# A change to a kernel

A Trainium2 kernel in Tile. Each change is traced through the code before it is run; then its result is given, and at the end why.

## The inputs

From the reference program:

~~~python
D_MODEL = 1024
BATCH = 1
SEQ = 512
DEPTH = 1
MEM_LEN = 256
MIX_WIDTH = D_MODEL
HGRN_WIDTH = MIX_WIDTH // 2
MLSTM_WIDTH = MIX_WIDTH - HGRN_WIDTH
HGRN_HEADS = 4
HGRN_HEAD_DIM = HGRN_WIDTH // HGRN_HEADS
MLSTM_HEADS = 4
MLSTM_HEAD_DIM = MLSTM_WIDTH // MLSTM_HEADS
CONV_WIDTH = 5
XATTN_HEADS = 4
XATTN_HEAD_DIM = D_MODEL // XATTN_HEADS
D_FF = 4 * D_MODEL
CHUNK = 64
NORM_EPS = 1e-6
MLSTM_FGATE_BIAS = 3.0
IN_SPLITS = (HGRN_WIDTH, HGRN_WIDTH, HGRN_WIDTH, HGRN_WIDTH, HGRN_WIDTH,
             MLSTM_WIDTH, MLSTM_WIDTH, MLSTM_WIDTH, MLSTM_WIDTH,
             MLSTM_HEADS, MLSTM_HEADS, MLSTM_HEADS, MLSTM_HEADS)
D_IN = 5 * HGRN_WIDTH + 4 * MLSTM_WIDTH + 4 * MLSTM_HEADS
kernel_name = "bidir_hgrn2_mlstm_hybrid_encoder"
_drawn_inputs = setup_inputs
def setup_inputs(seed: int = 0) -> dict:
    key = jax.random.key(seed)
    ks = jax.random.split(key, 20)
    def nrm(k, shape, scale):
        return jax.random.normal(k, shape, jnp.float32) * scale
    def gain(k, shape):
        return 1.0 + 0.05 * jax.random.normal(k, shape, jnp.float32)
    fgate_offset = jnp.concatenate([jnp.zeros((D_IN - 2 * MLSTM_HEADS,), jnp.float32),
                                    jnp.full((2 * MLSTM_HEADS,), MLSTM_FGATE_BIAS, jnp.float32)])
    return {
        "x": nrm(ks[0], (BATCH, SEQ, D_MODEL), 1.0),
        "mem": nrm(ks[1], (BATCH, MEM_LEN, D_MODEL), 1.0),
        "norm_mix": gain(ks[2], (DEPTH, D_MODEL)),
        "norm_xattn": gain(ks[3], (DEPTH, D_MODEL)),
        "norm_mem": gain(ks[4], (DEPTH, D_MODEL)),
        "norm_mlp": gain(ks[5], (DEPTH, D_MODEL)),
        "norm_final": gain(ks[6], (D_MODEL,)),
        "w_in": nrm(ks[7], (DEPTH, D_MODEL, D_IN), D_MODEL ** -0.5),
        "b_in": nrm(ks[8], (DEPTH, D_IN), 0.02) + fgate_offset,
        "hgrn_lb_logits": nrm(ks[9], (2, DEPTH, HGRN_WIDTH), 0.5),
        "hgrn_norm": gain(ks[10], (DEPTH, HGRN_WIDTH)),
        "mlstm_conv_w": nrm(ks[11], (DEPTH, CONV_WIDTH, 2 * MLSTM_WIDTH), CONV_WIDTH ** -0.5),
        "mlstm_conv_b": nrm(ks[12], (DEPTH, 2 * MLSTM_WIDTH), 0.02),
        "mlstm_norm": gain(ks[13], (DEPTH, MLSTM_WIDTH)),
        "w_out": nrm(ks[14], (DEPTH, MIX_WIDTH, D_MODEL), MIX_WIDTH ** -0.5),
        "w_xq": nrm(ks[15], (DEPTH, D_MODEL, D_MODEL), D_MODEL ** -0.5),
        "w_xkv": nrm(ks[16], (DEPTH, D_MODEL, 2 * D_MODEL), D_MODEL ** -0.5),
        "w_xo": nrm(ks[17], (DEPTH, D_MODEL, D_MODEL), D_MODEL ** -0.5),
        "w_up": nrm(ks[18], (DEPTH, D_MODEL, D_FF), D_MODEL ** -0.5),
        "w_down": nrm(ks[19], (DEPTH, D_FF, D_MODEL), D_FF ** -0.5),
    }
def setup_inputs(seed=0):
    import zlib
    import numpy as np
    out = dict(_drawn_inputs(seed))
    spreads = {}
    factors = {'norm_xattn': 8.0,
     'norm_mem': 8.0,
     'hgrn_norm': 2.713,
     'mlstm_conv_b': 8.0,
     'mlstm_norm': 3.136,
     'norm_mlp': 6.197}
    for name, (base, spread) in spreads.items():
        noise = np.random.default_rng([zlib.crc32(name.encode()), seed]).standard_normal(out[name].shape)
        drawn = base * np.exp(spread * noise) if base else spread * noise
        out[name] = __import__('jax').numpy.asarray(drawn.astype(out[name].dtype))
    for name, factor in factors.items():
        out[name] = (out[name] * factor).astype(out[name].dtype)
    return out
~~~

## The kernel

This version passes the check below. Parts that the changes do not touch are left out, as marked.

~~~python
from contextlib import ExitStack
import numpy as np
import concourse.bass as bass
import concourse.tile as tile
from concourse import mybir
from concourse._compat import with_exitstack
F32 = mybir.dt.float32
F32R = mybir.dt.float32r
U8 = mybir.dt.uint8
AF = mybir.ActivationFunctionType
ALU = mybir.AluOpType
AX = mybir.AxisListType
PSUM = bass.MemoryType.PSUM
P = 128
S = 512
D = 1024
M = 256
KT = D // P
NT = S // P
NH = 4
EPS = 1e-6
NEG = -1.0e30
KSCALE = float(128 ** -0.5)
XSCALE = float(256 ** -0.5)
V_XATTN, V_MEM, V_MLP = 0, 8, 16
V_Q, V_FF, V_FB, V_G = 24, 28, 32, 36
V_MQK, V_MO, V_GATE = 40, 48, 52
V_HN, V_MN = 53, 57
V_CW, V_CB, V_LB = 61, 101, 109
NV = 117
C_ID, C_MF, C_MB, C_SEL, NC1 = 0, 128, 256, 384, 392
C_INC, C_SUF, C_ISUF, C_PRE, C_ONE = 0, 128, 256, 384, 512
NC_ = NC1 + 640
LEVELS = (1, 2, 4, 8, 16, 32, 64)
def _split_order():
    def d(m, c0, n):
        return [("d", m, 0, c0 + P * i) for i in range(n)]
    def t(m, k0, c0, n=4):
        return [("t", m, k0 + 2 * i, c0) for i in range(n)]
    seq = t("in", 0, 1536)
# ... lines 41 to 54 left out
SEQ = _split_order()
SIDX = {key: i for i, key in enumerate(SEQ)}
@with_exitstack
def trunk(ctx: ExitStack, tc: tile.TileContext, x, mem, wpk, wgate, vec, cst, lmask, rmask, rows, out):
    nc = tc.nc
    sb = ctx.enter_context(tc.tile_pool(name="sb", bufs=1))
    psm = ctx.enter_context(tc.tile_pool(name="psm", bufs=4, space=PSUM))
    pss = ctx.enter_context(tc.tile_pool(name="pss", bufs=4, space=PSUM))
    v, sc, gp, pe = nc.vector, nc.scalar, nc.gpsimd, nc.tensor
    cnt = [0]
    def nm(s):
        cnt[0] += 1
        return f"{s}_{cnt[0]}"
    def T(tag, w, bufs, dt=F32):
        return sb.tile([P, w], dt, tag=tag, name=nm(tag), bufs=bufs)
    def mmb():
        return psm.tile([P, 512], F32, tag="mm", name=nm("mm"))
    def smb():
        return pss.tile([P, 512], F32, tag="sm", name=nm("sm"))
    def tiny(w):
        return sb.tile([P, w], F32, tag=f"tiny{w}", name=nm("tiny"), bufs=2 if w == 8 else 6)
    def ap(t, off, *dims):
        a = t[:, :]
        return bass.AP(a.tensor, a.offset + off, [list(a.ap[0])] + [list(d) for d in dims])
    A16 = lambda: T("as", 2560, 2)
    A4 = lambda dt=F32: T("a4", 1024, 11, dt)
    T2 = lambda: T("t2", 516, 5)
    G4 = lambda dt=F32: T("gate", 1024, 2, dt)
    VV = lambda: T("vv", 516, 8)
    XT = lambda: [T("xT", 4096, 2, F32R) for _ in range(2)]
    YT1 = lambda: T("yT", 1024, 8, F32R)
    hl = lambda t: (t[:, 0:512], t[:, 512:1024])
    cs = sb.tile([P, NC1], F32, name="cs")
    vc = sb.tile([P, NV], F32, name="vc")
    lm = sb.tile([P, len(LEVELS) * P], U8, name="lm")
    ident = cs[:, C_ID:C_ID + P]
    gmix = G4()
    xin = [A16(), A16()]
    xtile = [xin[t // 2][:, (t % 2) * 1024:(t % 2) * 1024 + 1024] for t in range(4)]
    misc = sb.tile([P, 64], F32, name="misc")
    nh = misc[:, 0:1]
    nh0 = misc[:, 1:2]
    gp.memset(nh0, -0.5)
    sc.activation(nh, nh0, AF.Copy)
    def load_x(t):
        nc.sync.dma_start(out=xtile[t], in_=x[t * P:t * P + P, :])
    load_x(0)
    nc.scalar.dma_start(out=gmix, in_=rows[0:1, :].to_broadcast([P, D]))
    nc.scalar.dma_start(out=cs, in_=cst[:, 0:NC1])
    def small_setup():
        lmf = A4()
        nc.sync.dma_start(out=vc, in_=vec)
        nc.sync.dma_start(out=lmf[:, 0:len(LEVELS) * P], in_=lmask)
        v.tensor_copy(lm, lmf[:, 0:len(LEVELS) * P])
        v.tensor_copy(selr, cs[:, C_SEL:C_SEL + 8])
        le, lr = tiny(8), tiny(8)
        lg = vc[:, V_LB:V_LB + 8]
        v.tensor_tensor(out=le, in0=lg, in1=lg, op=ALU.subtract)
        sc.activation(le, le, AF.Exp)
        v.reciprocal(lr, le)
        v.tensor_tensor(out=le, in0=le, in1=lr, op=ALU.mult)
        v.tensor_tensor(out=lb[:, 0:8], in0=le, in1=le, op=ALU.subtract)
        v.tensor_scalar(out=lb[:, 8:16], in0=lb[:, 0:8], scalar1=-1.0, scalar2=1.0, op0=ALU.mult, op1=ALU.add)
        v.tensor_scalar(out=negb, in0=vc[:, V_FF:V_FF + 8], scalar1=-1.0, scalar2=None, op0=ALU.mult)
    selr = sb.tile([P, 8], F32R, name="selr")
    lb = misc[:, 10:26]
    negb = misc[:, 2:10]
    def rstd_of(ss, w, n):
        ms = tiny(w)
        v.tensor_scalar(out=ms, in0=ss, scalar1=1.0 / n, scalar2=EPS, op0=ALU.mult, op1=ALU.add)
        r = tiny(w)
        gp.tensor_tensor(out=r, in0=ms, in1=nh.to_broadcast([P, w]), op=ALU.pow)
        return r, ms
    st_tiles, hl_tiles = {}, {}
    def load(i):
        if i >= len(SEQ) or i in st_tiles:
            return
        t = T("st", 1024, 3)
        nc.sync.dma_start(out=t, in_=wpk[i])
        st_tiles[i] = t
    def split(i):
        if i >= len(SEQ) or i in hl_tiles:
            return
        load(i)
        s = st_tiles[i]
        hi, lo = T("wh", 1024, 3, F32R), T("wl", 1024, 3, F32R)
        split_out(hi, lo, s)
        hl_tiles[i] = (hi, lo)
    def weights(key):
        i = SIDX[key]
        with tc.high_priority():
            for n in range(i, i + 3):
                split(n)
            load(i + 3)
        return hl_tiles[i]
    def split_out(dst_hi, dst_lo, src):
        sc.activation(dst_hi, src, AF.Copy)
        v.tensor_tensor(out=dst_lo, in0=src, in1=dst_hi.bitcast(F32), op=ALU.subtract)
    def mm3(ps, ah, al, bh, bl, first, last):
        pe.matmul(ps, lhsT=ah, rhs=bh, start=first, stop=False)
        pe.matmul(ps, lhsT=ah, rhs=bl, start=False, stop=False)
        pe.matmul(ps, lhsT=al, rhs=bh, start=False, stop=last)
    def xk(tiles, n=512):
        o = []
        for k in range(8):
            t = tiles[k // 4]
            b = (k % 4) * 2 * n
            o.append((t[:, b:b + n], t[:, b + n:b + 2 * n]))
        return o
    def proj_d(mat, c0, xs, n=512, count=2):
        for j in range(count):
            wh, wl = weights(("d", mat, 0, c0 + P * j))
            ps = mmb()
            for k in range(8):
                z = slice(k * P, k * P + P)
                mm3(ps[:, :n], wh[:, z], wl[:, z], xs[k][0], xs[k][1], k == 0, k == 7)
            yield ps
    def proj_t(mat, k0, c0, xs, ntile=4, mid=None, late=False):
        acc = [mmb() for _ in range(ntile)]
        def part(t, q, w):
            for k in range(2):
                kk = 2 * q + k
                xh, xl = xs[kk][0][:, t * P:t * P + P], xs[kk][1][:, t * P:t * P + P]
                z = slice(k * 512, k * 512 + 512)
                mm3(acc[t], xh, xl, w[0][:, z], w[1][:, z], kk == 0, kk == 7)
        for q in range(2 if late else 3):
            if q == 2 and mid is not None:
                mid()
            w = weights(("t", mat, k0 + 2 * q, c0))
            for t in range(ntile):
                part(t, q, w)
        tail = [(q, weights(("t", mat, k0 + 2 * q, c0))) for q in range(2 if late else 3, 4)]
        for t in range(ntile):
            for q, w in tail:
                part(t, q, w)
            yield t, acc[t]
    xT = XT()
    load(0)
# ... lines 193 to 195 left out
    load_x(3)
    junk = G4()
    for t in range(4):
        xt = xtile[t]
        ss = tiny(1)
        sc.activation(junk, xt, AF.Square, accum_out=ss)
        r, _ = rstd_of(ss, 1, D)
        for g in range(2):
            xg = xt[:, g * 512:g * 512 + 512]
            v.scalar_tensor_tensor(out=xg, in0=xg, scalar=r, in1=gmix[:, g * 512:g * 512 + 512], op0=ALU.mult, op1=ALU.mult)
            ps = smb()
            for k in range(4):
                pe.transpose(ps[:, k * P:k * P + P], xg[:, k * P:k * P + P], ident)
            p3 = ps[:, :].rearrange("p (k t) -> p k t", t=P)
            hi = ap(xT[g], t * P, [1024, 4], [1, P])
            lo = ap(xT[g], 512 + t * P, [1024, 4], [1, P])
            split_out(hi, lo, p3)
        if t == 0:
            split(0)
    small_setup()
    xs = xk(xT)
    vh = []
    def bias_row(i):
        b = T2()
        nc.sync.dma_start(out=b[:, 0:512], in_=rows[1 + i // 2:2 + i // 2, (i % 2) * 512:(i % 2) * 512 + 512].to_broadcast([P, 512]))
        return b
    bvh = bias_row(0)
    for t, ps in proj_t("in", 0, 1536, xs):
        d = VV()
        v.tensor_tensor(out=d[:, 0:512], in0=ps, in1=bvh[:, 0:512], op=ALU.add)
        vh.append(d)
    ys = [hl(YT1()) for _ in range(8)]
    def hgrn_evac(p, which, psums, st):
        for j, ps in psums:
            h = 2 * p + j
            if which == 0:
                sg = T2()
                bq = vc[:, V_Q + h:V_Q + h + 1]
                sc.activation(sg[:, 0:512], ps, AF.Sigmoid, bias=bq)
                qt = T2()
                v.scalar_tensor_tensor(out=qt[:, 0:512], in0=ps, scalar=bq, in1=sg[:, 0:512], op0=ALU.add, op1=ALU.mult)
                st[h] = {"q": qt}
            else:
                dr = which - 1
                s_ = st[h]
                if dr == 0:
                    s_["f"], s_["k"] = A4(), A4()
                z = slice(dr * 512, dr * 512 + 512)
                c = dr * 4 + h
                sg = s_["f"][:, z]
                sc.activation(sg, ps, AF.Sigmoid, bias=vc[:, V_FF + c:V_FF + c + 1])
                kk = s_["k"][:, z]
                sc.activation(kk, ps, AF.Sigmoid, bias=negb[:, c:c + 1], scale=-1.0)
                oml, lbc = lb[:, 8 + c:9 + c], lb[:, c:c + 1]
                v.tensor_scalar(out=sg, in0=sg, scalar1=oml, scalar2=lbc, op0=ALU.mult, op1=ALU.add)
                v.tensor_scalar(out=kk, in0=kk, scalar1=oml, scalar2=None, op0=ALU.mult)
    def hgrn_chain(h, s_):
        q, f, k = s_["q"], s_["f"], s_["k"]
        q2 = A4()
        v.tensor_tensor(out=q2[:, 0:512], in0=q[:, 0:512], in1=f[:, 512:1024], op=ALU.mult)
        v.tensor_tensor(out=q2[:, 512:1024], in0=q[:, 0:512], in1=f[:, 0:512], op=ALU.mult)
        A = A16()
        Adiag = ap(A, 0, [512 + P, 4], [1, P])
        kc = T2()
        v.tensor_tensor(out=kc[:, 0:512], in0=k[:, 0:512], in1=k[:, 512:1024], op=ALU.add)
        ps = smb()
        for w in range(4):
            z = slice(w * P, w * P + P)
            pe.matmul(ps[:, z], lhsT=kc[:, z], rhs=q[:, z], start=True, stop=True)
        sc.activation(Adiag, ps[:, :].rearrange("p (w t) -> p w t", t=P), AF.Copy)
        yield
        for li, L in enumerate(LEVELS):
            nb = 512 // (2 * L)
            kc = T2()
            sc.activation(kc[:, 0:512].rearrange("p (b e j) -> p b e j", e=2, j=L),
                          ap(k, 0, [2 * L, nb], [512 + L, 2], [1, L]), AF.Copy)
            ps = smb()
            for w in range(4):
                z = slice(w * P, w * P + P)
                pe.matmul(ps[:, z], lhsT=kc[:, z],
                          rhs=ap(q2, w * P, [2 * L, P // (2 * L)], [512 + L, 2], [1, L]), start=True, stop=True)
            v.copy_predicated(Adiag, lm[:, li * P:li * P + P].unsqueeze(1).to_broadcast([P, 4, P]),
                              ps[:, :].rearrange("p (w t) -> p w t", t=P))
            update(q2, k, f, L)
            yield
        ps = smb()
        for b in range(2):
            w0, w1 = slice(b * 256, b * 256 + P), slice(b * 256 + P, b * 256 + 256)
            pe.matmul(ps[:, b * 256 + P:b * 256 + 256], lhsT=k[:, w0], rhs=q2[:, 512 + b * 256 + P:512 + b * 256 + 256], start=True, stop=True)
            pe.matmul(ps[:, b * 256:b * 256 + P], lhsT=k[:, 512 + b * 256 + P:512 + b * 256 + 256], rhs=q2[:, w0], start=True, stop=True)
        sc.activation(ap(A, P, [1024 + 256, 2], [1, P]), ap(ps, P, [256, 2], [1, P]), AF.Copy)
        sc.activation(ap(A, 512, [1024 + 256, 2], [1, P]), ap(ps, 0, [256, 2], [1, P]), AF.Copy)
        update(q2, k, f, 128)
        yield
        for dr in range(2):
            ps = smb()
            for i in range(2):
                if dr == 0:
                    pe.matmul(ps[:, i * 256:i * 256 + 256], lhsT=k[:, i * P:i * P + P], rhs=q2[:, 768:1024], start=True, stop=True)
                else:
                    pe.matmul(ps[:, i * 256:i * 256 + 256], lhsT=k[:, 768 + i * P:768 + i * P + P], rhs=q2[:, 0:256], start=True, stop=True)
            dst = ap(A, 256, [512, 2], [1, 256]) if dr == 0 else ap(A, 1024, [512, 2], [1, 256])
            sc.activation(dst, ps[:, :].rearrange("p (i t) -> p i t", t=256), AF.Copy)
        yield
        ps = smb()
        for t in range(4):
            for s in range(4):
                pe.matmul(ps[:, t * P:t * P + P], lhsT=A[:, s * 512 + t * P:s * 512 + t * P + P],
                          rhs=vh[s][:, h * P:h * P + P], start=(s == 0), stop=(s == 3))
        o = T2()
        sc.activation(o[:, 0:512], ps, AF.Copy)
        yield
        yield from head_out(o, s_["gate"], V_HN + h, h)
    def update(q2, k, f, L):
        nb = 512 // (2 * L)
# ... lines 311 to 326 left out
    def head_out(o, gate, gcol, idx):
        junk = T2()
        ss = tiny(4)
        for t in range(4):
            z = slice(t * P, t * P + P)
            sc.activation(junk[:, z], o[:, z], AF.Square, accum_out=ss[:, t:t + 1])
        r, _ = rstd_of(ss, 4, P)
        v.tensor_tensor(out=o[:, 0:512].rearrange("p (t e) -> p t e", e=P),
                        in0=o[:, 0:512].rearrange("p (t e) -> p t e", e=P),
                        in1=r.unsqueeze(2).to_broadcast([P, 4, P]), op=ALU.mult)
        ps = smb()
        for t in range(4):
            z = slice(t * P, t * P + P)
            pe.transpose(ps[:, z], o[:, z], ident)
        v.scalar_tensor_tensor(out=gate, in0=ps, scalar=vc[:, gcol:gcol + 1], in1=gate, op0=ALU.mult, op1=ALU.mult)
        split_out(ys[idx][0], ys[idx][1], gate)
        yield
    ml = {}
    def gates_proj():
        gst = T("st", 1024, 3)
        nc.sync.dma_start(out=gst[:, 0:1024], in_=wgate)
        gh, gl = T("wh", 1024, 3, F32R), T("wl", 1024, 3, F32R)
        split_out(gh, gl, gst)
        ps = mmb()
        for k in range(8):
            z = slice(k * P, k * P + P)
            mm3(ps, gh[:, z], gl[:, z], xs[k][0], xs[k][1], k == 0, k == 7)
        grow = A4()
        sc.activation(grow[:, 0:512], ps, AF.Identity, bias=vc[:, V_GATE:V_GATE + 1])
        ml["grow"] = grow
    def gates_chain():
        grow = ml["grow"]
        ps = smb()
        for t in range(4):
            pe.transpose(ps[:, t * P:t * P + P], grow[:, t * P:t * P + P], ident)
        gt = sb.tile([P, 64], F32, name="gt")
        v.tensor_copy(gt[:, :].rearrange("p (w g h) -> p w g h", g=4, h=4), ap(ps, 0, [P, 4], [32, 4], [1, 4]))
        ig = ap(gt, 0, [16, 4], [1, 8])
        z = ap(gt, 8, [16, 4], [1, 8])
        w3 = lambda t: t[:, :].rearrange("p (w c) -> p w c", c=8)
        az, u, s, s2, pl = tiny(32), tiny(32), tiny(32), tiny(32), tiny(32)
        v.scalar_tensor_tensor(out=w3(az), in0=z, scalar=-1.0, in1=z, op0=ALU.mult, op1=ALU.min)
        sc.activation(u, az, AF.Exp)
# ... lines 370 to 386 left out
        bd = sb.tile([P, 128], F32, name="bd")
# ... lines 388 to 407 left out
        ps = smb()
# ... lines 409 to 413 left out
        nc.sync.dma_start(out=rm[0:64, 0:512], in_=rmask)
        yield
        fm = A4()
        Fr, mr = fm[:, 0:512], fm[:, 512:1024]
        gp.memset(Fr[0:64, 0:512], 0.0)
        gp.memset(mr[0:64, 0:512], 0.0)
        def rows_ap(t, dr):
            a = t[0:4, 0:512] if dr == 0 else t[32:36, 0:512]
            if dr == 0:
                return a
            return bass.AP(a.tensor, a.offset + 511, [list(a.ap[0]), [-1, 512]])
        for dr in range(2):
            v.tensor_tensor_scan(out=rows_ap(mr, dr), data0=rows_ap(lrow, dr), data1=rows_ap(grow, dr),
                                 initial=0.0, op0=ALU.add, op1=ALU.max)
            v.tensor_tensor_scan(out=rows_ap(Fr, dr), data0=rows_ap(rm, dr), data1=rows_ap(lrow, dr),
                                 initial=0.0, op0=ALU.mult, op1=ALU.add)
        yield
        v.tensor_tensor(out=Fr[0:64, 0:512], in0=Fr[0:64, 0:512], in1=mr[0:64, 0:512], op=ALU.subtract)
        ar = sb.tile([64, 1024], F32R, name="ar")
        split_out(ar[:, 0:512], ar[:, 512:1024], Fr[0:64, 0:512])
        ml["ar"] = ar
        ps = smb()
        for t in range(4):
            pe.transpose(ps[:, t * 64:t * 64 + 64], mr[0:64, t * P:t * P + P], ident[0:64, 0:64])
        em = sb.tile([P, 32], F32, name="em")
        sc.activation(em[:, :].rearrange("p (w g h) -> p w g h", g=2, h=4), ap(ps, 0, [64, 4], [32, 2], [1, 4]), AF.Exp, scale=-1.0)
        ml["em"] = em
        yield
    mv = []
    def mv_proj():
        b = bias_row(1)
        for t, ps in proj_t("in", 0, 3584, xs):
            d = VV()
            gp.memset(ap(d, P, [129, 4], [1, 1]), 1.0)
            v.tensor_tensor(out=ap(d, 0, [129, 4], [1, P]), in0=ps[:, :].rearrange("p (h e) -> p h e", e=P),
                            in1=b[:, 0:512].rearrange("p (h e) -> p h e", e=P), op=ALU.add)
            mv.append(d)
            yield
    mq = {}
    def conv_evac(h, isk, ps):
        c = (4 if isk else 0) + h
        pad = T2()
        gp.memset(pad[:, 0:2], 0.0)
        gp.memset(pad[:, 514:516], 0.0)
        sc.activation(pad[:, 2:514], ps, AF.Identity, bias=vc[:, V_MQK + c:V_MQK + c + 1])
        acc = T2()
        a = acc[:, 0:512]
        cw = lambda j: vc[:, V_CW + j * 8 + c:V_CW + j * 8 + c + 1]
        v.tensor_scalar(out=a, in0=pad[:, 0:512], scalar1=cw(0), scalar2=vc[:, V_CB + c:V_CB + c + 1], op0=ALU.mult, op1=ALU.add)
        for j in range(1, 5):
            v.scalar_tensor_tensor(out=a, in0=pad[:, j:j + 512], scalar=cw(j), in1=a, op0=ALU.mult, op1=ALU.add)
        sg = pad[:, 0:512]
        sc.activation(sg, a, AF.Sigmoid)
        if not isk:
            mq[h] = A4()
        v.scalar_tensor_tensor(out=mq[h][:, isk * 512:isk * 512 + 512], in0=a, scalar=KSCALE if isk else 1.0,
                               in1=sg, op0=ALU.mult, op1=ALU.mult)
    def mlstm_chain(h, gate):
        q, k = mq[h][:, 0:512], mq[h][:, 512:1024]
        St = A16()
        bcol, ar, em = ml["bd"], ml["ar"], ml["em"]
        for dr in range(2):
            pa = smb()
            lw = selr[0:64, dr * 4 + h:dr * 4 + h + 1].to_broadcast([64, P])
            pe.matmul(pa, lhsT=lw, rhs=ar[:, 0:512], start=True, stop=False)
            pe.matmul(pa, lhsT=lw, rhs=ar[:, 512:1024], start=False, stop=True)
            am = T2()
            cm = cs[:, C_MF + dr * P:C_MF + dr * P + P]
            v.tensor_tensor(out=am[:, 0:512].rearrange("p (w t) -> p w t", t=P), in0=pa[:, :].rearrange("p (w t) -> p w t", t=P),
                            in1=cm.unsqueeze(1).to_broadcast([P, 4, P]), op=ALU.add)
            for ws in range(4):
                for wt in (range(ws, 4) if dr == 0 else range(0, ws + 1)):
                    gap = abs(wt - ws)
                    col = ws * 640 + ((wt - ws) * P if dr == 0 else (4 - ws) * P + wt * P)
                    src = (am if gap == 0 else pa)[:, wt * P:wt * P + P]
                    sc.activation(St[:, col:col + P], src, AF.Exp, bias=bcol(gap, ws, dr, h))
            yield
        for ws in range(4):
            ps = smb()
            pe.matmul(ps, lhsT=k[:, ws * P:ws * P + P], rhs=q, start=True, stop=True)
            nf = 512 - ws * P
            a = St[:, ws * 640:ws * 640 + nf]
            v.tensor_tensor(out=a, in0=a, in1=ps[:, ws * P:512], op=ALU.mult)
            a = St[:, ws * 640 + nf:ws * 640 + 640]
            v.tensor_tensor(out=a, in0=a, in1=ps[:, 0:(ws + 1) * P], op=ALU.mult)
            if ws % 2 == 1:
                yield
        ho = T2()
        for wt in range(4):
            ps = smb()
            for dr in range(2):
                wss = list(range(0, wt + 1)) if dr == 0 else list(range(wt, 4))
                for i, ws in enumerate(wss):
                    col = ws * 640 + ((wt - ws) * P if dr == 0 else (4 - ws) * P + wt * P)
                    pe.matmul(ps[:, dr * 129:dr * 129 + 129], lhsT=St[:, col:col + P], rhs=mv[ws][:, h * 129:h * 129 + 129],
                              start=(i == 0), stop=(i == len(wss) - 1))
            den = ap(ps, P, [129, 2], [1, 1])
            e2 = ap(em, wt * 8 + h, [4, 2], [1, 1])
            nd = tiny(2)
            n3 = nd[:, :].unsqueeze(2)
            v.tensor_scalar(out=n3, in0=den, scalar1=-1.0, scalar2=None, op0=ALU.mult)
            v.tensor_tensor(out=n3, in0=n3, in1=den, op=ALU.max)
            v.tensor_tensor(out=n3, in0=n3, in1=e2, op=ALU.max)
            rd = tiny(2)
            v.reciprocal(rd, nd)
            z = slice(wt * P, wt * P + P)
            sc.activation(ho[:, z], ps[:, 0:P], AF.Copy, scale=rd[:, 0:1])
            v.scalar_tensor_tensor(out=ho[:, z], in0=ps[:, 129:257], scalar=rd[:, 1:2], in1=ho[:, z], op0=ALU.mult, op1=ALU.add)
            if wt % 2 == 1:
                yield
        yield from head_out(ho, gate, V_MN + h, 4 + h)
    chains = []
    def step(n=1):
        for _ in range(n):
            for g in list(chains):
                try:
                    next(g)
                except StopIteration:
                    chains.remove(g)
    def drain():
        while chains:
            step()
    hst = {}
    def hgrn_proj(p):
        for which, g in enumerate((0, 512, 1024)):
            for j, ps in enumerate(proj_d("in", g + 256 * p, xs)):
                hgrn_evac(p, which, [(j, ps)], hst)
                step()
    def gate_proj(c0, bcol, silu):
        gt = G4()
        for j, ps in enumerate(proj_d("in", c0, xs)):
            g = gt[:, j * 512:j * 512 + 512]
            b = vc[:, bcol + j:bcol + j + 1]
            sc.activation(g, ps, AF.Sigmoid, bias=b)
            if silu:
                v.scalar_tensor_tensor(out=g, in0=ps, scalar=b, in1=g, op0=ALU.add, op1=ALU.mult)
            step()
        return gt
    def qk_proj(p):
        for isk in range(2):
            for j, ps in enumerate(proj_d("in", 2560 + 512 * isk + 256 * p, xs)):
                conv_evac(2 * p + j, isk, ps)
                step()
    gates_proj()
    chains.append(gates_chain())
    hgrn_proj(0)
    drain()
    def hgrn_start(p):
        gt = gate_proj(2048 + 256 * p, V_G + 2 * p, True)
        for j in range(2):
            hst[2 * p + j]["gate"] = gt[:, j * 512:j * 512 + 512]
            chains.append(hgrn_chain(2 * p + j, hst[2 * p + j]))
    def mlstm_start(p, gt):
        for j in range(2):
            chains.append(mlstm_chain(2 * p + j, gt[:, j * 512:j * 512 + 512]))
    hgrn_start(0)
    hgrn_proj(1)
    drain()
    hgrn_start(1)
    qk_proj(0)
    for _ in mv_proj():
        step(1)
    mo0 = gate_proj(4096, V_MO, False)
    drain()
    memT = [A4(F32R) for _ in range(4)]
    ms = [(memT[k // 2][:, (k % 2) * 512:(k % 2) * 512 + 256], memT[k // 2][:, (k % 2) * 512 + 256:(k % 2) * 512 + 512])
          for k in range(8)]
    mt = [A4(), A4()]
    for t in range(2):
        a = mt[t]
        nc.sync.dma_start(out=a, in_=mem[t * P:t * P + P, :])
        s2_ = tiny(2)
        for c in range(2):
            jk = smb()
            sc.activation(jk, a[:, c * 512:c * 512 + 512], AF.Square, accum_out=s2_[:, c:c + 1])
        ss = tiny(1)
        v.tensor_tensor(out=ss, in0=s2_[:, 0:1], in1=s2_[:, 1:2], op=ALU.add)
        r, _ = rstd_of(ss, 1, D)
        v.tensor_scalar(out=a, in0=a, scalar1=r, scalar2=None, op0=ALU.mult)
    for k in range(8):
        ps = smb()
        for t in range(2):
            pe.transpose(ps[:, t * P:t * P + P], mt[t][:, k * P:k * P + P], ident)
        g = vc[:, V_MEM + k:V_MEM + k + 1]
        hi, lo = ms[k]
        sc.activation(hi, ps[:, 0:256], AF.Copy, scale=g)
        v.scalar_tensor_tensor(out=lo, in0=ps[:, 0:256], scalar=g, in1=hi.bitcast(F32), op0=ALU.mult, op1=ALU.subtract)
    mlstm_start(0, mo0)
    qk_proj(1)
    mo1 = gate_proj(4352, V_MO + 2, False)
    drain()
    mlstm_start(1, mo1)
    kT = [A4(F32R) for _ in range(4)]
    for i in range(4):
        for j, ps in enumerate(proj_d("kv", 256 * i, ms, 256)):
            split_out(kT[i][:, j * 512:j * 512 + 256], kT[i][:, j * 512 + 256:j * 512 + 512], ps[:, :256])
            step()
    drain()
    mvx = {}
    for c in range(2):
        for t, ps in proj_t("kv", 0, 1024 + 512 * c, ms, 2):
            d = A4(F32R)
            split_out(d[:, 0:512], d[:, 512:1024], ps)
            mvx[t, c] = d
    xr = {}
    for c in range(2):
        for t in range(4):
            xr[t, c] = VV()[:, 0:512]
            nc.sync.dma_start(out=xr[t, c], in_=x[t * P:t * P + P, c * 512:c * 512 + 512])
    def stats(ssum, t, c):
        junk = T2()
        sc.activation(junk[:, 0:512], xr[t, c], AF.Square, accum_out=ssum[:, 2 * t + c:2 * t + c + 1])
    def proj_res(mat, k0, src, tgt, st, mid=None):
        for c in range(2):
            for t, ps in proj_t(mat, k0, 512 * c, src, mid=mid if c == 0 else None):
                v.tensor_tensor(out=xr[t, c], in0=ps, in1=xr[t, c], op=ALU.add)
                stats(st, t, c)
                transp(tgt, t, c)
    def transp(tgt, t, c):
        dst, gcol = tgt
        ps = smb()
        for k in range(4):
            pe.transpose(ps[:, k * P:k * P + P], xr[t, c][:, k * P:k * P + P], ident)
        for k in range(4):
            g = vc[:, gcol + 4 * c + k:gcol + 4 * c + k + 1]
            hi = dst[c][:, k * 1024 + t * P:k * 1024 + t * P + P]
            lo = dst[c][:, k * 1024 + 512 + t * P:k * 1024 + 512 + t * P + P]
            sc.activation(hi, ps[:, k * P:k * P + P], AF.Copy, scale=g)
            v.scalar_tensor_tensor(out=lo, in0=ps[:, k * P:k * P + P], scalar=g, in1=hi.bitcast(F32), op0=ALU.mult, op1=ALU.subtract)
    def rstd_tok(st, n=1.0):
        s4 = tiny(4)
        v.tensor_tensor(out=s4[:, :].unsqueeze(2), in0=ap(st, 0, [2, 4], [1, 1]), in1=ap(st, 1, [2, 4], [1, 1]), op=ALU.add)
        ms_ = tiny(4)
        v.tensor_scalar(out=ms_, in0=s4, scalar1=1.0 / D, scalar2=EPS, op0=ALU.mult, op1=ALU.add)
        return ms_
    st1 = misc[:, 26:34]
    x2T = XT()
    proj_res("out", 0, ys, (x2T, V_XATTN), st1)
    x2 = xk(x2T)
    ms1 = rstd_tok(st1)
    esc = misc[:, 50:58]
    gp.tensor_tensor(out=esc[:, 0:4], in0=ms1, in1=nh.to_broadcast([P, 4]), op=ALU.pow)
    v.tensor_scalar(out=esc[:, 0:4], in0=esc[:, 0:4], scalar1=XSCALE, scalar2=None, op0=ALU.mult)
    v.tensor_scalar(out=esc[:, 4:8], in0=esc[:, 0:4], scalar1=-1.0, scalar2=None, op0=ALU.mult)
    os_ = [None] * 8
    qd = {}
    def xq_proj(h):
        qd[h] = []
        for ps in proj_d("xq", 256 * h, x2):
            d = YT1()
            split_out(d[:, 0:512], d[:, 512:1024], ps)
            qd[h].append(d)
    pT, pp = {}, {}
    def scores(h):
        pp[h] = [smb(), smb()]
        for t in range(4):
            ps = smb()
            for j in range(2):
                qh, ql = qd[h][j][:, t * P:t * P + P], qd[h][j][:, 512 + t * P:512 + t * P + P]
                kh, kl = kT[h][:, j * 512:j * 512 + 256], kT[h][:, j * 512 + 256:j * 512 + 512]
                mm3(ps[:, 0:256], qh, ql, kh, kl, j == 0, j == 1)
            mx = tiny(1)
            v.tensor_reduce(out=mx, in_=ps[:, 0:256], op=ALU.max, axis=AX.X)
            v.tensor_tensor(out=mx, in0=mx, in1=esc[:, 4 + t:5 + t], op=ALU.mult)
            pr = T2()
            sm = tiny(1)
            sc.activation(pr[:, 0:256], ps[:, 0:256], AF.Exp, bias=mx, scale=esc[:, t:t + 1], accum_out=sm)
            rs = tiny(1)
            v.reciprocal(rs, sm)
            v.tensor_scalar(out=pr[:, 0:256], in0=pr[:, 0:256], scalar1=rs, scalar2=None, op0=ALU.mult)
            for j in range(2):
                pe.transpose(pp[h][j][:, t * P:t * P + P], pr[:, j * P:j * P + P], ident)
        pT[h] = T("as", 2560, 2, F32R)
        for j in range(2):
            split_out(pT[h][:, j * 1024:j * 1024 + 512], pT[h][:, j * 1024 + 512:j * 1024 + 1024], pp[h][j])
    def pv(h, bank=mmb):
        for j in range(2):
            ps = bank()
            for kt in range(2):
                vt = mvx[kt, h // 2]
                e0 = (h % 2) * 256 + j * P
                mm3(ps, vt[:, e0:e0 + P], vt[:, 512 + e0:512 + e0 + P], pT[h][:, kt * 1024:kt * 1024 + 512],
                    pT[h][:, kt * 1024 + 512:kt * 1024 + 1024], kt == 0, kt == 1)
            d = YT1()
            split_out(d[:, 0:512], d[:, 512:1024], ps)
            os_[2 * h + j] = hl(d)
    xq_proj(0)
    for h in range(4):
        if h < 3:
            xq_proj(h + 1)
        scores(h)
        if h > 0:
            pv(h - 1)
    st2 = misc[:, 34:42]
    x3T = XT()
    proj_res("xo", 0, os_, (x3T, V_MLP), st2, lambda: pv(3, smb))
    x3 = xk(x3T)
    ms2 = rstd_tok(st2)
    r2 = misc[:, 58:62]
    v.reciprocal(r2, ms2)
    pending = []
    def finish(t, r):
        sc.activation(xr[t, 0], xr[t, 0], AF.Copy, scale=r)
        nc.sync.dma_start(out=out[t * P:t * P + P, 0:512], in_=xr[t, 0])
        z = xr[t, 1]
        v.scalar_tensor_tensor(out=z, in0=z, scalar=r, in1=gfin[:, 512:1024], op0=ALU.mult, op1=ALU.mult)
        nc.scalar.dma_start(out=out[t * P:t * P + P, 512:1024], in_=z)
    st3 = misc[:, 42:50]
    for f in range(4):
        if f % 2 == 0:
            act = [hl(YT1()) for _ in range(8)]
        else:
            act = [hl(A4(F32R)) for _ in range(8)]
        for i in range(4):
            for j, ps in enumerate(proj_d("up", 1024 * f + 256 * i, x3)):
                rl = T2()[:, 0:512]
                sc.activation(rl, ps, AF.Relu)
                v.tensor_tensor(out=rl, in0=rl, in1=rl, op=ALU.mult)
                split_out(act[2 * i + j][0], act[2 * i + j][1], rl)
        for c in range(2):
            fin = f == 3
            if fin and c == 0:
                gfin = G4()
                nc.sync.dma_start(out=gfin, in_=rows[3:4, :].to_broadcast([P, D]))
            for t, ps in proj_t("down", 8 * f, 512 * c, act, late=fin and c == 1):
                z = xr[t, c]
                v.scalar_tensor_tensor(out=z, in0=ps, scalar=r2[:, t:t + 1], in1=z, op0=ALU.mult, op1=ALU.add)
                if not fin:
                    continue
                stats(st3, t, c)
                if c == 0:
                    v.tensor_tensor(out=z, in0=z, in1=gfin[:, 0:512], op=ALU.mult)
                    continue
                s1 = tiny(1)
                v.tensor_tensor(out=s1, in0=st3[:, 2 * t:2 * t + 1], in1=st3[:, 2 * t + 1:2 * t + 2], op=ALU.add)
                r, _ = rstd_of(s1, 1, D)
                pending.append((t, r))
                if len(pending) > 1:
                    finish(*pending.pop(0))
    finish(*pending.pop(0))
def _consts():
    i = np.arange(P)
    tau, s = i[:, None], i[None, :]
    c = np.zeros((P, NC_), np.float32)
    c[:, C_ID:C_ID + P] = tau == s
    c[:, NC1 + C_INC:NC1 + C_INC + P] = tau <= s
    c[:, NC1 + C_SUF:NC1 + C_SUF + P] = tau > s
    c[:, NC1 + C_ISUF:NC1 + C_ISUF + P] = tau >= s
    c[:, NC1 + C_PRE:NC1 + C_PRE + P] = tau < s
    c[:, NC1 + C_ONE:NC1 + C_ONE + P] = 1.0
    c[:, C_MF:C_MF + P] = np.where(tau <= s, 0.0, NEG)
    c[:, C_MB:C_MB + P] = np.where(tau >= s, 0.0, NEG)
    for j in range(8):
        c[j if j < 4 else 28 + j, C_SEL + j] = 1.0
    lmask = np.zeros((P, len(LEVELS) * P), np.float32)
    for n, L in enumerate(LEVELS):
        lmask[:, n * P:n * P + P] = (tau // (2 * L) == s // (2 * L)) & (tau // L != s // L)
    rmask = np.ones((64, S), np.float32)
    rmask[:32, 0::P] = 0.0
    rmask[32:, P - 1::P] = 0.0
    return c, lmask, rmask
def kernel(**inputs):
    import concourse.bacc as _bacc
    from concourse.bass_utils import run_bass_kernel_spmd as _run
    g = {k: np.asarray(a) for k, a in inputs.items()}
    f32 = np.float32
    x, mem = g["x"][0], g["mem"][0]
    mats = {"in": g["w_in"][0], "kv": g["w_xkv"][0], "out": g["w_out"][0], "xq": g["w_xq"][0],
            "xo": g["w_xo"][0], "up": g["w_up"][0], "down": g["w_down"][0]}
    wpk = np.empty((len(SEQ), P, 1024), f32)
    for i, (kind, m, k0, c0) in enumerate(SEQ):
        W = mats[m]
# ... lines 786 to 797 left out
    def put(c, a):
        a = np.asarray(a).reshape(-1, P)
        vec[:, c:c + a.shape[0]] = a.T
# ... lines 801 to 817 left out
    rows = np.zeros((4, D), f32)
    rows[0] = g["norm_mix"][0]
    rows[1, 0:512] = b_in[1536:2048]
    rows[1, 512:1024] = b_in[3584:4096]
    rows[3] = g["norm_final"]
    nc = _bacc.Bacc("TRN2", target_bir_lowering=False, num_devices=1)
    arrays, args = {}, []
    for name, a in (("x", x), ("mem", mem), ("wpk", wpk), ("wgate", wgate), ("vec", vec), ("cst", cst),
# ... lines 826 to 828 left out
        args.append(nc.dram_tensor(f"in_{name}", a.shape, mybir.dt.from_np(a.dtype), kind="ExternalInput").ap())
    o = nc.dram_tensor("out_0", (S, D), F32, kind="ExternalOutput").ap()
# ... lines 831 to 835 left out
~~~

## The check

Each version is built for the chip and then run in the instruction-level simulator with its race detector on. The run must end, and the outputs must be finite and agree with the reference within bounds. A version can fail by a data race, a semaphore race, a deadlock, NaN or inf, wrong values, a read of memory that it has not written, or a refusal by the build. The simulator fills memory that was never written with NaN and refuses most reads of bytes that still belong to an earlier tile. Tile gives a tile its slot at its first write; tiles of one tag take their slots in the order in which the code first writes them, while other ready work may be reordered; a deadlock over slots is found when the kernel is built.

## Change 1, to the kernel above

~~~diff
--- before.py
+++ after.py
@@ -1,4 +1,5 @@
 from contextlib import ExitStack
+from itertools import chain
 import numpy as np
 import concourse.bass as bass
 import concourse.tile as tile
@@ -88,7 +89,7 @@
     vc = sb.tile([P, NV], F32, name="vc")
     lm = sb.tile([P, len(LEVELS) * P], U8, name="lm")
     ident = cs[:, C_ID:C_ID + P]
-    gmix = G4()
+    grow1 = G4()
     xin = [A16(), A16()]
     xtile = [xin[t // 2][:, (t % 2) * 1024:(t % 2) * 1024 + 1024] for t in range(4)]
     misc = sb.tile([P, 64], F32, name="misc")
@@ -99,14 +100,18 @@
     def load_x(t):
         nc.sync.dma_start(out=xtile[t], in_=x[t * P:t * P + P, :])
     load_x(0)
-    nc.scalar.dma_start(out=gmix, in_=rows[0:1, :].to_broadcast([P, D]))
+    nc.scalar.dma_start(out=grow1[0:1, :], in_=rows[0:1, :])
     nc.scalar.dma_start(out=cs, in_=cst[:, 0:NC1])
+    one1 = misc[0:1, 63:64]
+    gp.memset(one1, 1.0)
+    gmix = [mmb(), mmb()]
+    for g in range(2):
+        pe.matmul(gmix[g], lhsT=one1.to_broadcast([1, P]), rhs=grow1[0:1, g * 512:g * 512 + 512], start=True, stop=True)
     def small_setup():
         lmf = A4()
         nc.sync.dma_start(out=vc, in_=vec)
         nc.sync.dma_start(out=lmf[:, 0:len(LEVELS) * P], in_=lmask)
         v.tensor_copy(lm, lmf[:, 0:len(LEVELS) * P])
-        v.tensor_copy(selr, cs[:, C_SEL:C_SEL + 8])
         le, lr = tiny(8), tiny(8)
         lg = vc[:, V_LB:V_LB + 8]
         v.tensor_tensor(out=le, in0=lg, in1=lg, op=ALU.subtract)
@@ -115,6 +120,7 @@
         v.tensor_tensor(out=le, in0=le, in1=lr, op=ALU.mult)
         v.tensor_tensor(out=lb[:, 0:8], in0=le, in1=le, op=ALU.subtract)
         v.tensor_scalar(out=lb[:, 8:16], in0=lb[:, 0:8], scalar1=-1.0, scalar2=1.0, op0=ALU.mult, op1=ALU.add)
+        v.tensor_copy(selr, cs[:, C_SEL:C_SEL + 8])
         v.tensor_scalar(out=negb, in0=vc[:, V_FF:V_FF + 8], scalar1=-1.0, scalar2=None, op0=ALU.mult)
     selr = sb.tile([P, 8], F32R, name="selr")
     lb = misc[:, 10:26]
@@ -178,11 +184,13 @@
                 z = slice(k * 512, k * 512 + 512)
                 mm3(acc[t], xh, xl, w[0][:, z], w[1][:, z], kk == 0, kk == 7)
         for q in range(2 if late else 3):
-            if q == 2 and mid is not None:
-                mid()
+            if mid is not None:
+                mid(q)
             w = weights(("t", mat, k0 + 2 * q, c0))
             for t in range(ntile):
                 part(t, q, w)
+        if mid is not None:
+            mid(3)
         tail = [(q, weights(("t", mat, k0 + 2 * q, c0))) for q in range(2 if late else 3, 4)]
         for t in range(ntile):
             for q, w in tail:
@@ -202,7 +210,7 @@
         r, _ = rstd_of(ss, 1, D)
         for g in range(2):
             xg = xt[:, g * 512:g * 512 + 512]
-            v.scalar_tensor_tensor(out=xg, in0=xg, scalar=r, in1=gmix[:, g * 512:g * 512 + 512], op0=ALU.mult, op1=ALU.mult)
+            v.scalar_tensor_tensor(out=xg, in0=xg, scalar=r, in1=gmix[g], op0=ALU.mult, op1=ALU.mult)
             ps = smb()
             for k in range(4):
                 pe.transpose(ps[:, k * P:k * P + P], xg[:, k * P:k * P + P], ident)
@@ -334,6 +342,7 @@
         v.tensor_tensor(out=o[:, 0:512].rearrange("p (t e) -> p t e", e=P),
                         in0=o[:, 0:512].rearrange("p (t e) -> p t e", e=P),
                         in1=r.unsqueeze(2).to_broadcast([P, 4, P]), op=ALU.mult)
+        yield
         ps = smb()
         for t in range(4):
             z = slice(t * P, t * P + P)
@@ -442,13 +451,12 @@
     mv = []
     def mv_proj():
         b = bias_row(1)
-        for t, ps in proj_t("in", 0, 3584, xs):
+        for t, ps in proj_t("in", 0, 3584, xs, mid=lambda q: step()):
             d = VV()
             gp.memset(ap(d, P, [129, 4], [1, 1]), 1.0)
             v.tensor_tensor(out=ap(d, 0, [129, 4], [1, P]), in0=ps[:, :].rearrange("p (h e) -> p h e", e=P),
                             in1=b[:, 0:512].rearrange("p (h e) -> p h e", e=P), op=ALU.add)
             mv.append(d)
-            yield
     mq = {}
     def conv_evac(h, isk, ps):
         c = (4 if isk else 0) + h
@@ -568,13 +576,13 @@
             chains.append(mlstm_chain(2 * p + j, gt[:, j * 512:j * 512 + 512]))
     hgrn_start(0)
     hgrn_proj(1)
-    drain()
     hgrn_start(1)
     qk_proj(0)
-    for _ in mv_proj():
-        step(1)
+    mv_proj()
     mo0 = gate_proj(4096, V_MO, False)
-    drain()
+    mlstm_start(0, mo0)
+    qk_proj(1)
+    mo1 = gate_proj(4352, V_MO + 2, False)
     memT = [A4(F32R) for _ in range(4)]
     ms = [(memT[k // 2][:, (k % 2) * 512:(k % 2) * 512 + 256], memT[k // 2][:, (k % 2) * 512 + 256:(k % 2) * 512 + 512])
           for k in range(8)]
@@ -598,23 +606,19 @@
         hi, lo = ms[k]
         sc.activation(hi, ps[:, 0:256], AF.Copy, scale=g)
         v.scalar_tensor_tensor(out=lo, in0=ps[:, 0:256], scalar=g, in1=hi.bitcast(F32), op0=ALU.mult, op1=ALU.subtract)
-    mlstm_start(0, mo0)
-    qk_proj(1)
-    mo1 = gate_proj(4352, V_MO + 2, False)
-    drain()
     mlstm_start(1, mo1)
     kT = [A4(F32R) for _ in range(4)]
     for i in range(4):
         for j, ps in enumerate(proj_d("kv", 256 * i, ms, 256)):
             split_out(kT[i][:, j * 512:j * 512 + 256], kT[i][:, j * 512 + 256:j * 512 + 512], ps[:, :256])
             step()
-    drain()
     mvx = {}
     for c in range(2):
-        for t, ps in proj_t("kv", 0, 1024 + 512 * c, ms, 2):
+        for t, ps in proj_t("kv", 0, 1024 + 512 * c, ms, 2, mid=lambda q: step()):
             d = A4(F32R)
             split_out(d[:, 0:512], d[:, 512:1024], ps)
             mvx[t, c] = d
+    drain()
     xr = {}
     for c in range(2):
         for t in range(4):
@@ -657,56 +661,66 @@
     v.tensor_scalar(out=esc[:, 4:8], in0=esc[:, 0:4], scalar1=-1.0, scalar2=None, op0=ALU.mult)
     os_ = [None] * 8
     qd = {}
-    def xq_proj(h):
+    def xattn_chain(h):
+        sp = [smb(), smb()]
+        for t in range(4):
+            ps = sp[t // 2][:, (t % 2) * 256:(t % 2) * 256 + 256]
+            for j in range(2):
+                qh, ql = qd[h][j][:, t * P:t * P + P], qd[h][j][:, 512 + t * P:512 + t * P + P]
+                kh, kl = kT[h][:, j * 512:j * 512 + 256], kT[h][:, j * 512 + 256:j * 512 + 512]
+                mm3(ps, qh, ql, kh, kl, j == 0, j == 1)
+        mx, sm, rs = tiny(4), tiny(4), tiny(4)
+        prs = []
+        for u in range(2):
+            v.tensor_reduce(out=mx[:, 2 * u:2 * u + 2], in_=sp[u][:, :].rearrange("p (t k) -> p t k", k=256), op=ALU.max, axis=AX.X)
+            v.tensor_tensor(out=mx[:, 2 * u:2 * u + 2], in0=mx[:, 2 * u:2 * u + 2], in1=esc[:, 4 + 2 * u:6 + 2 * u], op=ALU.mult)
+            pr = T2()
+            for i in range(2):
+                t = 2 * u + i
+                sc.activation(pr[:, i * 256:i * 256 + 256], sp[u][:, i * 256:i * 256 + 256], AF.Exp, bias=mx[:, t:t + 1],
+                              scale=esc[:, t:t + 1], accum_out=sm[:, t:t + 1])
+            v.reciprocal(rs[:, 2 * u:2 * u + 2], sm[:, 2 * u:2 * u + 2])
+            for i in range(2):
+                z = pr[:, i * 256:i * 256 + 256]
+                v.tensor_scalar(out=z, in0=z, scalar1=rs[:, 2 * u + i:2 * u + i + 1], scalar2=None, op0=ALU.mult)
+            prs.append(pr)
+        yield
+        pp = [smb(), smb()]
+        for t in range(4):
+            for j in range(2):
+                c = (t % 2) * 256 + j * P
+                pe.transpose(pp[j][:, t * P:t * P + P], prs[t // 2][:, c:c + P], ident)
+        pT = T("as", 2560, 2, F32R)
+        for j in range(2):
+            split_out(pT[:, j * 1024:j * 1024 + 512], pT[:, j * 1024 + 512:j * 1024 + 1024], pp[j])
+        yield
+        for j in range(2):
+            ps = mmb() if h < 2 else smb()
+            for kt in range(2):
+                vt = mvx[kt, h // 2]
+                e0 = (h % 2) * 256 + j * P
+                mm3(ps, vt[:, e0:e0 + P], vt[:, 512 + e0:512 + e0 + P], pT[:, kt * 1024:kt * 1024 + 512],
+                    pT[:, kt * 1024 + 512:kt * 1024 + 1024], kt == 0, kt == 1)
+            d = YT1()
+            split_out(d[:, 0:512], d[:, 512:1024], ps)
+            os_[2 * h + j] = hl(d)
+    for h in range(4):
         qd[h] = []
         for ps in proj_d("xq", 256 * h, x2):
             d = YT1()
             split_out(d[:, 0:512], d[:, 512:1024], ps)
             qd[h].append(d)
-    pT, pp = {}, {}
-    def scores(h):
-        pp[h] = [smb(), smb()]
-        for t in range(4):
-            ps = smb()
-            for j in range(2):
-                qh, ql = qd[h][j][:, t * P:t * P + P], qd[h][j][:, 512 + t * P:512 + t * P + P]
-                kh, kl = kT[h][:, j * 512:j * 512 + 256], kT[h][:, j * 512 + 256:j * 512 + 512]
-                mm3(ps[:, 0:256], qh, ql, kh, kl, j == 0, j == 1)
-            mx = tiny(1)
-            v.tensor_reduce(out=mx, in_=ps[:, 0:256], op=ALU.max, axis=AX.X)
-            v.tensor_tensor(out=mx, in0=mx, in1=esc[:, 4 + t:5 + t], op=ALU.mult)
-            pr = T2()
-            sm = tiny(1)
-            sc.activation(pr[:, 0:256], ps[:, 0:256], AF.Exp, bias=mx, scale=esc[:, t:t + 1], accum_out=sm)
-            rs = tiny(1)
-            v.reciprocal(rs, sm)
-            v.tensor_scalar(out=pr[:, 0:256], in0=pr[:, 0:256], scalar1=rs, scalar2=None, op0=ALU.mult)
-            for j in range(2):
-                pe.transpose(pp[h][j][:, t * P:t * P + P], pr[:, j * P:j * P + P], ident)
-        pT[h] = T("as", 2560, 2, F32R)
-        for j in range(2):
-            split_out(pT[h][:, j * 1024:j * 1024 + 512], pT[h][:, j * 1024 + 512:j * 1024 + 1024], pp[h][j])
-    def pv(h, bank=mmb):
-        for j in range(2):
-            ps = bank()
-            for kt in range(2):
-                vt = mvx[kt, h // 2]
-                e0 = (h % 2) * 256 + j * P
-                mm3(ps, vt[:, e0:e0 + P], vt[:, 512 + e0:512 + e0 + P], pT[h][:, kt * 1024:kt * 1024 + 512],
-                    pT[h][:, kt * 1024 + 512:kt * 1024 + 1024], kt == 0, kt == 1)
-            d = YT1()
-            split_out(d[:, 0:512], d[:, 512:1024], ps)
-            os_[2 * h + j] = hl(d)
-    xq_proj(0)
-    for h in range(4):
-        if h < 3:
-            xq_proj(h + 1)
-        scores(h)
-        if h > 0:
-            pv(h - 1)
+            step()
+        chains.append(xattn_chain(h))
+        step()
+    def xo_mid(q):
+        if q == 3:
+            drain()
+        else:
+            step()
     st2 = misc[:, 34:42]
     x3T = XT()
-    proj_res("xo", 0, os_, (x3T, V_MLP), st2, lambda: pv(3, smb))
+    proj_res("xo", 0, os_, (x3T, V_MLP), st2, xo_mid)
     x3 = xk(x3T)
     ms2 = rstd_tok(st2)
     r2 = misc[:, 58:62]
@@ -735,7 +749,12 @@
             if fin and c == 0:
                 gfin = G4()
                 nc.sync.dma_start(out=gfin, in_=rows[3:4, :].to_broadcast([P, D]))
-            for t, ps in proj_t("down", 8 * f, 512 * c, act, late=fin and c == 1):
+            guard = ExitStack()
+            gen = proj_t("down", 8 * f, 512 * c, act, late=fin and c == 1)
+            first = next(gen)
+            if fin and c == 1:
+                guard.enter_context(tc.manual_schedule(engines={mybir.EngineType.DVE, mybir.EngineType.Activation}))
+            for t, ps in chain([first], gen):
                 z = xr[t, c]
                 v.scalar_tensor_tensor(out=z, in0=ps, scalar=r2[:, t:t + 1], in1=z, op0=ALU.mult, op1=ALU.add)
                 if not fin:
@@ -750,7 +769,9 @@
                 pending.append((t, r))
                 if len(pending) > 1:
                     finish(*pending.pop(0))
-    finish(*pending.pop(0))
+                if t == 3:
+                    finish(*pending.pop(0))
+            guard.close()
 def _consts():
     i = np.arange(P)
     tau, s = i[:, None], i[None, :]
~~~

### Trace

1. Hunks in order.
   - `chain` is imported.
   - `gmix` becomes `grow1` (tag gate). One row is loaded, and two `mm` banks are filled by a K=1 matmul with `one1` = `misc[0:1, 63:64]`.
   - The `selr` copy moves down.
   - `proj_t` calls `mid(q)` for every q, then `mid(3)`.
   - The norm reads `gmix[g]` from PSUM.
   - `head_out` gains a `yield` before its `smb()`.
   - `mv_proj` is a plain function that steps the chains through `mid`.
   - The `drain()` after `hgrn_proj(1)` goes, as do those after `gate_proj(4096...)`, after `mo1` and after the kT loop. One `drain()` follows mvx. `mlstm_start(0)` and `qk_proj(1)` move up.
   - Cross attention becomes `xattn_chain` (tags sm, mm, t2, tiny4, as, yT), with `xo_mid`.
   - The last "down" loop gets `first = next(gen)`, a `manual_schedule` guard, and `finish` inside the loop.

2. Broadcast by matmul. `one1` is column 63. The other `misc` columns in use end at 61 (`r2` is 58:62), so there is no overlap. Only partition 0 of `grow1` is written, by the row DMA, and only `grow1[0:1, ...]` is read. Both operands are fp32 at partition 0, and each output is 512 fp32, one bank. Each product is 1.0 times the gain. The Vector instruction takes `xg` from SBUF and `gmix[g]` from PSUM. The Trainium skill's PSUM page allows at most one tensor input from PSUM, and that holds here.

3. Do the two gmix banks starve `proj_t`? `mm` has 4 slots and gmix holds 2. `acc[2]` and `acc[3]` wait for the last norm reads at t=3. Those reads need x, `r` and gmix, and no later `mm` tile. This closes.

4. `selr` is still copied from `cs` before any `mlstm_chain` reads it. `small_setup()` runs before the first projection. This closes.

5. Removed drain after `hgrn_proj(1)`. Segments of `hgrn_chain`, counting each `next`:
   - n1: q2, A and the diagonal block.
   - n2 to n8: the seven `LEVELS`.
   - n9: the cross blocks and `update(..., 128)`.
   - n10: the two far blocks.
   - n11: the product `lhsT=A[:, ...]` with `vh`, the last read of A.
   - n12: norm.
   - n13: the rest of `head_out`.

   `update` is partly left out. The count does not depend on it, because the yields of `hgrn_chain` are printed.

6. Trips. After the kept `drain()` following `hgrn_proj(0)`, `hgrn_start(0)` appends h0 and h1. `hgrn_proj(1)` has three groups of two, so 6 steps: both chains stand at n6. `hgrn_start(1)` runs `gate_proj` with 2 steps: both stand at n8. Then h2 and h3 are appended. `qk_proj(0)` has 4 steps:
   - s1: h0 n9, h1 n9, h2 n1, h3 n1.
   - s2: h0 n10, h1 n10, h2 n2, h3 n2.
   - s3: h0 n11, h1 n11, h2 n3, h3 n3.
   - s4: h0 n12, and so on.

7. Tag `as`: `A16 = lambda: T("as", 2560, 2)` has 2 slots. h0 and h1 hold both from their n1 until their n11 in s3. In s1, h2 reaches `sc.activation(Adiag, ps[...], AF.Copy)`, the first write of a third A. No slot is free. In the old code the drain ended h0 and h1 before h2 was appended, so this never arose.

8. Is the late slot only a wait? Other ready work may be reordered ahead of h2's copy, so h0 n9 to n11 could run and free the slot. The question is whether those need anything that h2 or h3 holds. The shared tag is `sm`, with 4 slots.

9. `sm` in code order:
   - s1: h0 n9 and h1 n9 each take a bank and return it through copies into their own A. h2 n1 writes `ps` with the diagonal matmuls from `kc` and `q`. Its only reader is the copy into h2's A, which has no slot, so bank 1 stays held. h3 n1 does the same and holds bank 2.
   - s2: h0 n10 and h1 n10 each use two banks in turn, evacuated by ScalarE into their existing A. Two banks are left for this, so they pass. h2 n2 writes its `ps` from `kc` and `q2`. Its reader is `v.copy_predicated(Adiag, ...)`, on the A without a slot: bank 3 is held. h3 n2 holds bank 4.
   - s3: h0 n11 begins with `ps = smb()` and matmuls `A[:, ...]` against `vh`. It needs a fifth bank.

10. Could h0 n11 take a bank before h2 n2 does? Tiles of one tag are first written in code order, and s2 stands before s3, so no. If h2 n2 or h3 n2 were itself held up for another slot, the n11 bank would still queue behind it. The `sm` banks of h2 and h3 wait for an `as` slot. The `as` slots wait for h0's and h1's n11 matmuls, and those wait for an `sm` bank. The cycle closes whatever the reordering.

11. Could h2's A take a slot from some other tile? The `xin` pair released theirs after the norm, and h0 and h1 took them in n1. No other `as` tile exists before this point, and the A of h0 is written again in n9 and n10. The cycle stands.

12. Is there an earlier stop through `a4` (11 slots)? h0 and h1 hold f, k and q2, six tiles. f and k of h2 and h3 add four, and `mq[0]` makes 11. In n9, `update` is the last call given `f`, so the two f tiles go free and the q2 of h2 and h3 fit. `mq[1]` is a twelfth and waits for h0 n10, where `k` and `q2` are last read. That alone is only a wait.

13. Tag gate: `grow1` and `junk` are dead, and the gates of pairs 0 and 1 make two of 2. This fits.

14. Cross attention. Chain 3 has n1 after its projection; `mid(0)` and `mid(1)` run its second and third parts. `os_[6]` and `os_[7]` are therefore set before q=3 reads them. Chains 0 and 1, the users of `mmb`, are finished before the xo accumulators are first written. In `sp`, each token group finishes its j=1 matmul before the next `start=True` clears the bank's bits, so no partial sum is lost.

15. The last loop: `first` is consumed once through `chain([first], gen)`, and the t=3 `finish` pops the one remaining entry. What `manual_schedule` does with ordering is not stated. The verdict does not rest on it.

16. Weighing. One fault was found: the removed drain lets pair 1 start while pair 0 owns both `as` slots, and four stuck `sm` banks then block pair 0's release. It holds on every schedule the slot rules allow, and the build would meet it before any value is computed. The forecast is a slot deadlock.

Verdict before the run: it deadlocks (chance of passing: 6 in 100).

### Result

The version deadlocked.

~~~text
DeadlockException: Deadlock detected!
Tile vv_573_3210 (needed by I-3211, InstDMACopy from kernel.py::626) is waiting for a slot of tag 'vv' of pool 'sb' (bufs=8); all of that tag's slots are held by vv_303_1774, vv_304_1783, vv_305_1792, vv_306_1801, vv_56_312, vv_57_320, vv_58_328, vv_59_336.
Tile as_214_1269 (needed by I-1277, InstActivation from kernel.py::273) is waiting for a slot of tag 'as' of pool 'sb' (bufs=2); all of that tag's slots are held by as_134_783, as_138_795.
Tile sm_242_1415 (needed by I-1416, InstMatmult from kernel.py::311) is waiting for a slot of tag 'sm' of pool 'pss' (bufs=4); all of that tag's slots are held by sm_216_1272, sm_220_1284, sm_233_1352, sm_235_1363.
Tile wh_286_1658 (needed by I-1660, InstActivation from kernel.py::157) is waiting for a slot of tag 'wh' of pool 'sb' (bufs=3); all of that tag's slots are held by wh_236_1372, wh_250_1475, wh_279_1606.
Tile st_302_1766 (needed by I-1767, InstDMACopy from kernel.py::139) is waiting for a slot of tag 'st' of pool 'sb' (bufs=3); all of that tag's slots are held by st_281_1610, st_288_1662, st_295_1714.
Tile mm_272_1567 (needed by I-1630, InstMatmult from kernel.py::160) is waiting for a slot of tag 'mm' of pool 'psm' (bufs=4); all of that tag's slots are held by mm_253_1481, mm_269_1564, mm_270_1565, mm_271_1566.
If the tiles on a line above must be live at the same time, raise bufs= for their tag or give some of them another tag.
  line 852, in kernel: with tile.TileContext(nc) as tc:
~~~

## Trying a fix

Steps 5 to 10 found this fault. as_214_1269 waits on as_134_783 and as_138_795, while sm_242_1415 finds all four banks held, sm_216_1272 first. Pair 1 must start only after both n11 reads of A; draining inside `hgrn_start` supplies that and keeps gate projection overlapped.

~~~diff
--- before.py
+++ after.py
@@ -569,4 +569,5 @@
     def hgrn_start(p):
         gt = gate_proj(2048 + 256 * p, V_G + 2 * p, True)
+        drain()
         for j in range(2):
             hst[2 * p + j]["gate"] = gt[:, j * 512:j * 512 + 512]
~~~

For p = 1 the drain ends h0 and h1 before h2 writes A; for p = 0 no chain is active. Two gates fill tag `gate`, and two q, two o and one junk fill the five `t2` slots. Later, h2 and h3 pass n11 before `mlstm_chain` first writes `St`, and finish before `mo1`. The left-out part of `update` and the newly reached `manual_schedule` remain the risks, smaller than the evidence for passing. Chance of passing: 84 in 100.

The patched version passed the check.

The run confirms that the drain inside `hgrn_start` cures the fault; the patched version was not run on a chip. "Pair 1 must start only after both n11 reads of A" is too strong: after n9, h2 and h3 would hold only two `sm` banks when n11 came. Given up is the overlap of pair 0's tail with `qk_proj(0)`; the two steps in `gate_proj` stay. No run tested the other hunks alone.

## Why change 1 failed

The check's rule decides the case: a tile gets its slot at its first write, and tiles of one tag are first written in code order. h0's n11, which would help to free an `as` slot, must therefore take its `sm` bank after h2 and h3 have taken all four, and those four are read only into the A tiles that wait for the `as` slots. Before the change, the `drain()` between `hgrn_proj(1)` and `hgrn_start(1)` ended pair 0 before pair 1 took an A.

On a chip. The build stops while the instructions are being ordered, so no program exists and nothing reaches a chip.

The trace in hindsight. The forecast was right, and by the real cause. Steps 6 to 10 decided it, and they hold. The patched version passed with only pair 1's start moved behind pair 0's end.

Step 11 and the `a4` count in step 12 partly rest on left-out lines (`update`, `gates_chain`). The message settles step 11, since both `as` holders are tiles of pair 0. Step 13 counted only the gates of pairs 0 and 1, not `mo0` and `mo1`; the passing run shows that these find slots in the patched version. It also shows that the `manual_schedule` block of step 15 builds and passes there, but not what it does with ordering.

To carry over. When a drain between two groups of interleaved generators is removed, count which part of each old generator last reads its scarce tile. Then count how many banks the new group fills, in code order, before that part, if those banks are read only into a tile that has no slot. If they are all the banks of the tag and that part must still take one, the build deadlocks.
